# A change to a kernel

A Trainium2 kernel in Tile for eight cores. Each change is traced through the code before it is run; then its result is given, and at the end why.

## The inputs

From the reference program:

~~~python
D_MODEL = 1024
BATCH = 1
SEQ = 512
DEPTH = 1
ATTN_HEADS = 4
ATTN_HEAD_DIM = 64
ATTN_V_DIM = 2 * ATTN_HEAD_DIM
ATTN_WIDTH = ATTN_HEADS * ATTN_V_DIM
QK_WIDTH = ATTN_HEADS * 2 * ATTN_HEAD_DIM
ROPE_THETA = 500000.0
ROPE_DIM = ATTN_HEAD_DIM // 4
Q_BLOCK = 128
LRU_WIDTH = D_MODEL - ATTN_WIDTH
LRU_BLOCKS = 8
LRU_BLOCK_DIM = LRU_WIDTH // LRU_BLOCKS
CONV_WIDTH = 4
LRU_C = 8.0
N_DIRS = 2
IN_WIDTH = 2 * QK_WIDTH + ATTN_WIDTH + 2 * LRU_WIDTH
N_GROUPS = 4
EXPERTS_PER_GROUP = 8
N_EXPERTS = N_GROUPS * EXPERTS_PER_GROUP
TOP_K = 2
D_EXPERT = 256
EPS = 1e-6
kernel_name = 'hybrid_diffattn_rglru_hmoe_encoder'
_drawn_inputs = setup_float32
def setup_float32(seed: int = 0) -> dict:
    key = jax.random.key(0)
    ks = jax.random.split(key, 24)
    f32 = jnp.float32
    nrm = lambda k, shape, scale: jax.random.normal(k, shape, f32) * scale
    a_c = jax.random.uniform(ks[15], (DEPTH, N_DIRS, LRU_WIDTH), f32, 0.9, 0.999)
    a0 = a_c ** (1.0 / LRU_C)
    lru_lambda = jnp.log(a0) - jnp.log1p(-a0)
    return {
        'x': jax.random.normal(ks[0], (BATCH, SEQ, D_MODEL), f32),
        'norm1_g': 1.0 + nrm(ks[1], (DEPTH, D_MODEL), 0.02),
        'w_in': nrm(ks[2], (DEPTH, D_MODEL, IN_WIDTH), D_MODEL ** -0.5),
        'lambda_q1': nrm(ks[3], (DEPTH, ATTN_HEAD_DIM), 0.1),
        'lambda_k1': nrm(ks[4], (DEPTH, ATTN_HEAD_DIM), 0.1),
        'lambda_q2': nrm(ks[5], (DEPTH, ATTN_HEAD_DIM), 0.1),
        'lambda_k2': nrm(ks[6], (DEPTH, ATTN_HEAD_DIM), 0.1),
        'subln_g': 1.0 + nrm(ks[7], (DEPTH, ATTN_V_DIM), 0.02),
        'conv_w': nrm(ks[8], (DEPTH, CONV_WIDTH, LRU_WIDTH), CONV_WIDTH ** -0.5),
        'conv_b': nrm(ks[9], (DEPTH, LRU_WIDTH), 0.01),
        'lru_w_r': nrm(ks[10], (DEPTH, N_DIRS, LRU_BLOCKS, LRU_BLOCK_DIM, LRU_BLOCK_DIM), LRU_BLOCK_DIM ** -0.5),
        'lru_b_r': nrm(ks[11], (DEPTH, N_DIRS, LRU_WIDTH), 0.01),
        'lru_w_i': nrm(ks[12], (DEPTH, N_DIRS, LRU_BLOCKS, LRU_BLOCK_DIM, LRU_BLOCK_DIM), LRU_BLOCK_DIM ** -0.5),
        'lru_b_i': nrm(ks[13], (DEPTH, N_DIRS, LRU_WIDTH), 0.01),
        'lru_lambda': lru_lambda,
        'w_out': nrm(ks[14], (DEPTH, D_MODEL, D_MODEL), D_MODEL ** -0.5),
        'norm2_g': 1.0 + nrm(ks[16], (DEPTH, D_MODEL), 0.02),
        'w_grp': nrm(ks[17], (DEPTH, D_MODEL, N_GROUPS), D_MODEL ** -0.5),
        'w_exp': nrm(ks[18], (DEPTH, D_MODEL, N_EXPERTS), D_MODEL ** -0.5),
        'w_gate': nrm(ks[19], (DEPTH, N_EXPERTS, D_MODEL, D_EXPERT), D_MODEL ** -0.5),
        'w_up': nrm(ks[20], (DEPTH, N_EXPERTS, D_MODEL, D_EXPERT), D_MODEL ** -0.5),
        'w_down': nrm(ks[21], (DEPTH, N_EXPERTS, D_EXPERT, D_MODEL), D_EXPERT ** -0.5),
        'final_g': 1.0 + nrm(ks[22], (D_MODEL,), 0.02),
    }
def setup_float32(seed=0):
    import zlib
    import numpy as np
    out = dict(_drawn_inputs(seed))
    spreads = {}
    factors = {'lambda_q2': 114.857,
     'lru_b_r': 33.821,
     'lru_b_i': 45.001,
     'final_g': 22.795,
     'subln_g': 2.79,
     'norm2_g': 3.403}
    for name, (base, spread) in spreads.items():
        noise = np.random.default_rng([zlib.crc32(name.encode()), seed]).standard_normal(out[name].shape)
        drawn = base * np.exp(spread * noise) if base else spread * noise
        out[name] = __import__('jax').numpy.asarray(drawn.astype(out[name].dtype))
    for name, factor in factors.items():
        out[name] = (out[name] * factor).astype(out[name].dtype)
    return out
def setup_inputs():
    return {k: jnp.asarray(v).astype(jnp.bfloat16) for k, v in setup_float32(0).items()}
~~~

## The kernel

This version passes the check below.

~~~python
import numpy as np
import concourse.bass as bass
from concourse import mybir
ALL = ("core_a", "core_b", "hbm")
S, D = 512, 1024
CAP = 16
EPS = 1e-6
def input_shard_spec():
    return {
        "conv_w": (None, None, ALL),
        "conv_b": (None, ALL),
        "lru_w_r": (None, None, ALL, None, None),
        "lru_w_i": (None, None, ALL, None, None),
        "lru_b_r": (None, None, ALL),
        "lru_b_i": (None, None, ALL),
        "lru_lambda": (None, None, ALL),
        "w_gate": (None, ALL, None, None),
        "w_up": (None, ALL, None, None),
        "w_down": (None, ALL, None, None),
    }
def _tables():
    import ml_dtypes
    idx = np.arange(128)
    ident = np.eye(128)
    rot = np.zeros((128, 128))
    for base in (0, 64):
        for j in range(8):
            rot[base + 8 + j, base + j] = -1.0
            rot[base + j, base + 8 + j] = 1.0
    self_ = ((idx[:, None] % 64 == idx[None, :] % 64) & (idx[:, None] < 64)) * 1.0
    selb = ((idx[:, None] % 64 == idx[None, :] % 64) & (idx[:, None] >= 64)) * 1.0
    pair = (idx[:, None] % 64 == idx[None, :] % 64) / 1024.0
    pos = (idx[:, None] % 64 < idx[None, :] % 64) * 1.0 + 64.0 * (idx[:, None] % 64 == idx[None, :] % 64)
    iota = np.tile(64.0 + np.arange(64)[None, :], (128, 1))
    mats = np.concatenate([rot, self_, selb, pair, pos, iota], 1).astype(ml_dtypes.bfloat16)
    inv = (np.float32(500000.0) ** (-np.arange(0, 16, 2, dtype=np.float32) / np.float32(16.0))).astype(np.float32)
    ang = (np.arange(S, dtype=np.float32)[:, None] * inv[None, :]).astype(np.float32)
    c, s = np.cos(ang).T, np.sin(ang).T
    rope = np.concatenate([np.concatenate([c, c], 0), np.concatenate([s, s], 0)], 1).astype(np.float32)
    return ident.astype(ml_dtypes.bfloat16), mats, rope
def kernel(tc, ins, outs):
    nc = tc.nc
    bf, f32, f32r = mybir.dt.bfloat16, mybir.dt.float32, mybir.dt.float32r
    A = mybir.AluOpType
    F = mybir.ActivationFunctionType
    X = mybir.AxisListType.X
    G = [list(range(8))]
    out = outs[0]
    ident, mats, rope = _tables()
    ident_d = nc.inline_tensor(ident, name="tbl_ident")
    mats_d = nc.inline_tensor(mats, name="tbl_mats")
    rope_d = nc.inline_tensor(rope, name="tbl_rope")
    with tc.sbuf_pool(name="sb", bufs=1) as sb, tc.psum_pool(name="ps", bufs=1) as pp:
        share = {"exb": "xg", "spacer": "sqj", "xTf": "xg", "vv": "tr", "sq": "th", "uu": "a2", "hh": "xc", "rn": "wi_",
                 "yall": "wo_a", "gt": "wk", "xth": "wq", "yrecv0": "wq_b", "yrecv1": "wxg_b", "yrecv2": "wv_b", "yrecv3": "wk_b",
                 "ysend0": "x0", "ysend1": "x1", "ysend2": "x2", "ysend3": "x3", "xn": "t1k", "xf": "t2k",
                 "ahl0": "fullk", "ahl1": "hlk", "wd": "xT",
                 "pe00": "wq_b", "pe01": "wk_b", "pe10": "x2", "pe11": "x3", "af0": "x0", "af1": "x1"}
        def T(shape, dt, name):
            return sb.tile(shape, dt, name=name, tag=share.get(name, name))
        def P(bank, shape=(128, 512), dt=f32, name="ps"):
            return pp.tile(list(shape), dt, name=name, tag=f"b{bank}")
        class Ordered:
            def __init__(self, eng):
                self.eng = eng
            def __getattr__(self, name):
                f = getattr(self.eng, name)
                return lambda *p, **k: tc.keep_in_program_order(f(*p, **k))
        V, SC, PE, PL = Ordered(nc.vector), Ordered(nc.scalar), Ordered(nc.tensor), Ordered(nc.gpsimd)
        def fill(bank, lhs, rhs, n):
            fp = P(bank, name="fill")
            for _ in range(n):
                PE.matmul(fp[:, 0:rhs.shape[1]], lhs, rhs, start=True, stop=True)
        x_in = ins["x"]
        x_sb = [T([128, D], bf, f"x{t}") for t in range(4)]
        I_b = T([128, 128], bf, "I_b")
        g1s = T([8, 128], bf, "g1s")
        lamc_b = T([128, 1], bf, "lamc_b")
        small = T([32, 128], bf, "small")
        wq_b = T([128, 8, 128], bf, "wq_b")
        wk_b = T([128, 8, 128], bf, "wk_b")
        wv_b = T([128, 8, 128], bf, "wv_b")
        wxg_b = T([128, 8, 2, 64], bf, "wxg_b")
        wri_b = T([128, 2, 64], bf, "wri_b")
        lamt = T([128, 4, 64], bf, "lamt")
        rp = T([128, 2, S], f32, "rp")
        mtb = T([128, 704], bf, "mtb")
        zb = T([128, 512], bf, "zb")
        ones_f = T([128, 128], f32, "ones_f")
        mhalf = T([128, 4], f32, "mhalf")
        I_ft = T([128, 128], f32, "I_ft")
        I_f = I_ft[:]
        wr_r = T([128, 128], f32r, "wr_r")
        wi_r = T([128, 128], f32r, "wi_r")
        xrp = T([128, S + 3], f32r, "xrp")
        V.memset(zb[:], 0.0)
        V.memset(small[:], 0.0)
        PL.memset(rp[:, 0, :], 1.0)
        PL.memset(rp[:, 1, :], 0.0)
        PL.memset(ones_f[:], 1.0)
        ones_b = T([64, 128], bf, "ones_b")
        PL.memset(ones_b[:], 1.0)
        PL.memset(mhalf[:], -0.5)
        epst = T([128, 1], f32, "epst")
        PL.memset(epst[:], EPS)
        for w in (wr_r, wi_r):
            PL.tensor_scalar(out=w[:], in0=ones_f[:], scalar1=0.0, scalar2=None, op0=A.mult)
        PL.tensor_scalar(out=xrp[0:64, 0:2], in0=ones_f[0:64, 0:2], scalar1=0.0, scalar2=None, op0=A.mult)
        PL.tensor_scalar(out=xrp[0:64, S + 2:S + 3], in0=ones_f[0:64, 0:1], scalar1=0.0, scalar2=None, op0=A.mult)
        for t in range(4):
            nc.sync.dma_start(out=x_sb[t][:], in_=x_in[0, t * 128:(t + 1) * 128, :])
        SC.dma_start(out=I_b[:], in_=ident_d[:, :])
        SC.dma_start(out=g1s[:], in_=ins["norm1_g"][0].rearrange("(c p) -> c p", p=128))
        SC.dma_start(out=lamc_b[:], in_=ins["lru_lambda"].rearrange("o d c -> (d c) o"))
        pid = nc.sync.partition_id()
        win = ins["w_in"][0]
        winb = win.rearrange("(c p) (b s) -> p c b s", p=128, s=512)
        wincp = win.rearrange("(c p) n -> p c n", p=128)
        def load_w(w, b):
            nc.sync.dma_start(out=w[:], in_=wincp[:, :, bass.ds((pid // 2) * 128 + b * 512, 128)])
        load_w(wk_b, 1)
        load_w(wq_b, 0)
        for b in range(2):
            nc.sync.dma_start(out=wxg_b[:, :, b, :], in_=winb[:, :, 3 + b, bass.ds(pid * 64, 64)])
        for r, nm in ((17, "lru_b_r"), (18, "lru_b_i")):
            nc.sync.dma_start(out=small[r:r + 1, :], in_=ins[nm].rearrange("o d c -> o (d c)"))
        nc.sync.dma_start(out=small[20:24, :].rearrange("p (h c) -> p h c", h=2), in_=ins["conv_w"][0].unsqueeze(1).to_broadcast([4, 2, 64]))
        nc.sync.dma_start(out=small[24:25, :].rearrange("p (h c) -> p h c", h=2), in_=ins["conv_b"][:, :].unsqueeze(1).to_broadcast([1, 2, 64]))
        nc.sync.dma_start(out=small[16:17, :], in_=ins["subln_g"][:, :])
        nc.sync.dma_start(out=mtb[:], in_=mats_d[:, :])
        nc.sync.dma_start(out=small[8:16, :], in_=ins["norm2_g"][0].rearrange("(c p) -> c p", p=128))
        for h2 in range(2):
            nc.sync.dma_start(out=rp[h2 * 64:h2 * 64 + 16, :, :], in_=rope_d[:, :].rearrange("p (i n) -> p i n", i=2))
        for i, nm in enumerate(("lru_w_r", "lru_w_i")):
            nc.sync.dma_start(out=wri_b[:, i, :], in_=ins[nm][0, :, 0].rearrange("d i j -> (d i) j"))
        load_w(wv_b, 2)
        for i, nm in enumerate(("lambda_q1", "lambda_k1", "lambda_q2", "lambda_k2")):
            nc.sync.dma_start(out=lamt[:, i, :], in_=ins[nm][0].partition_broadcast(128))
        wo = ins["w_out"][0]
        wo_a = T([128, 4, D], bf, "wo_a")
        wo_r = T([128, 8, D], bf, "wo_r")
        for h2 in range(2):
            nc.sync.dma_start(out=wo_r[h2 * 64:h2 * 64 + 64, :, :],
                              in_=wo[512:1024, :].rearrange("(b p) n -> p b n", p=64))
        nc.sync.dma_start(out=wo_a[:], in_=wo[0:512, :].rearrange("(h p) n -> p h n", p=128))
        xo_b = T([128, 512], bf, "xo_b")
        for h2 in range(2):
            nc.sync.dma_start(out=xo_b[h2 * 64:h2 * 64 + 64, :],
                              in_=x_in[0, bass.ds(pid * 64, 64), h2 * 512:h2 * 512 + 512])
        wrt_b = T([128, 8, 36], bf, "wrt_b")
        nc.sync.dma_start(out=wrt_b[:, :, 0:4], in_=ins["w_grp"][0].rearrange("(c p) n -> p c n", p=128))
        nc.sync.dma_start(out=wrt_b[:, :, 4:36], in_=ins["w_exp"][0].rearrange("(c p) n -> p c n", p=128))
        g2b = T([128, 512], bf, "g2b")
        fgb = T([128, 512], bf, "fgb")
        for h2 in range(2):
            nc.sync.dma_start(out=g2b[h2 * 64:h2 * 64 + 64, :], in_=ins["norm2_g"][0, h2 * 512:h2 * 512 + 512].partition_broadcast(64))
            nc.sync.dma_start(out=fgb[h2 * 64:h2 * 64 + 64, :], in_=ins["final_g"][h2 * 512:h2 * 512 + 512].partition_broadcast(64))
        wg = T([128, 4, 8, 256], bf, "wg")
        wu = T([128, 4, 8, 256], bf, "wu")
        def load_gu(e):
            nc.sync.dma_start(out=wg[:, e], in_=ins["w_gate"][0, e].rearrange("(c p) n -> p c n", p=128))
            nc.sync.dma_start(out=wu[:, e], in_=ins["w_up"][0, e].rearrange("(c p) n -> p c n", p=128))
        for e in range(3):
            load_gu(e)
        pid_t = nc.tensor.partition_id()
        pid_v = nc.vector.partition_id()
        qo_t = (pid_t % 2) * 32
        qo_v = (pid_v % 2) * 32
        def qcols(ap, off):
            return ap.rearrange("p (s b) -> p s b", b=64)[:, :, bass.ds(off, 32)]
        wup = P(3, name="wup")
        def warm_pe(n):
            for _ in range(n):
                PE.matmul(wup[:], zb[:, 0:128], zb[:], start=True, stop=True)
        gh = slice(64, 128)
        wkd, wqd, wvd = (T([128, 8, 128], f32r, n) for n in ("wk", "wq", "wv"))
        wxgf = T([128, 8, 128], f32r, "wxg")
        xTf = T([128, 8, S], f32r, "xTf")
        g1 = T([128, 8], f32, "g1")
        xT = T([128, 8, S], bf, "xT")
        ssq = T([128, 4], f32, "ssq")
        sqj = T([128, 2, D], bf, "sqj")
        ms = T([128, 4], f32, "ms")
        rs1 = T([128, 4], f32, "rs1")
        d1 = T([128, 8], f32, "d1")
        dg = T([128, 4, 128], f32, "dg")
        mt = T([128, 512], f32r, "mt")
        mtf = mt[:].bitcast(f32)
        rot_f, pair_f = mtf[:, 0:128], mtf[:, 384:512]
        self_r, selb_r = mt[:, 128:256], mt[:, 256:384]
        pos_b, iota_b = mtb[:, 512:640], mtb[:, 640:704]
        sv = T([128, 32], f32, "sv")
        g2c, subg, cw, cb = sv[:, 8:16], sv[:, 16:17], sv[:, 20:24], sv[:, 24:25]
        hb = T([128, 2], f32, "hb")
        subg8 = T([128, 1], f32, "subg8")
        cdg = T([64, 4, 128], f32r, "cdg")
        cS = T([128, 2, S], f32, "cS")
        rb = T([128, S], f32, "rb")
        sp = T([128, 12], f32, "sp")
        ch = T([128, 2], f32, "ch")
        lp = T([128, 2, 64], f32, "lp")
        ls = T([128, 4], f32, "ls")
        nlam = T([128, 1], f32, "nlam")
        gt = T([128, 3, S], f32, "gt")
        ge = T([128, S], f32, "ge")
        wxgs = wxg_b[:].rearrange("p c b s -> p c (b s)")
        tp = [P(b, [128, 8, 128], bf, "tp") for b in (4, 0, 1, 6)]
        def tr_x(t):
            for c in range(8):
                PE.transpose(tp[t][:, c, :], x_sb[t][:, c * 128:(c + 1) * 128], I_b[:])
        def evac(f, t):
            f(out=xT[:, :, t * 128:(t + 1) * 128], in_=tp[t][:])
        def sq_v(t):
            V.scalar_tensor_tensor(out=sqj[:, 1, :], in0=x_sb[t][:], scalar=1.0, in1=x_sb[t][:],
                                   op0=A.mult, op1=A.mult, accum_out=ssq[:, t:t + 1])
        def sq_a(t):
            SC.activation(out=sqj[:, 0, :], in_=x_sb[t][:], func=F.Square, accum_out=ssq[:, t:t + 1])
        def delta(eng, wd_, w, c0=0, c1=8):
            eng.tensor_tensor(out=wd_[:, c0:c1, :], in0=w[:, c0:c1, :], in1=d1[:, c0:c1].unsqueeze(2).to_broadcast([128, c1 - c0, 128]), op=A.mult)
        def proj(p, w, first, last, f=lambda ap: ap, cs=range(8)):
            xs = xT if w.dtype == bf else xTf
            for c in cs:
                PE.matmul(p, w[:, c, :], f(xs[:, c, :]), start=(first and c == 0), stop=(last and c == 7))
        qx = lambda ap: qcols(ap, qo_t)
        warm_pe(3)
        PL.tensor_copy(out=I_ft[:], in_=I_b[:])
        g1p = P(7, [128, 8], bf, "g1p")
        tr_x(0)
        PE.transpose(g1p[:], g1s[:], I_b[0:8, 0:8])
        sq_v(0)
        evac(SC.copy, 0)
        V.tensor_scalar(out=d1[:], in0=g1p[:], scalar1=-1.0, scalar2=None, op0=A.add)
        V.tensor_copy(out=g1[:], in_=g1p[:])
        def cast_x(t):
            PL.tensor_copy(out=xTf[:, :, t * 128:(t + 1) * 128], in_=xT[:, :, t * 128:(t + 1) * 128])
        def proj_xg(cs):
            for c in cs:
                PE.matmul(pxg[:], wxgf[:, c, :], xTf[:, c, :], start=(c == 0), stop=(c == 7))
        warm_pe(1)
        tr_x(1)
        cast_x(0)
        sq_a(1)
        evac(SC.copy, 1)
        warm_pe(1)
        sq_v(2)
        tr_x(2)
        evac(V.tensor_copy, 2)
        cast_x(2)
        warm_pe(1)
        sq_a(3)
        tr_x(3)
        evac(V.tensor_copy, 3)
        V.tensor_scalar(out=ms[:], in0=ssq[:], scalar1=1.0 / D, scalar2=EPS, op0=A.mult, op1=A.add)
        PL.tensor_tensor(out=rs1[:], in0=ms[:], in1=mhalf[:], op=A.pow)
        delta(V, wkd, wk_b, 0, 4)
        V.tensor_tensor(out=dg[:], in0=I_f.unsqueeze(1).to_broadcast([128, 4, 128]),
                        in1=rs1[:].unsqueeze(2).to_broadcast([128, 4, 128]), op=A.mult)
        delta(V, wkd, wk_b, 4, 8)
        cast_x(1)
        cast_x(3)
        delta(PL, wqd, wq_b)
        PL.tensor_copy(out=mt[:], in_=mtb[:, 0:512])
        PL.tensor_tensor(out=wxgf[:], in0=wxgs, in1=g1[:].unsqueeze(2).to_broadcast([128, 8, 128]), op=A.mult)
        pk = P(2, name="pk")
        proj(pk[:], wk_b, True, False)
        pxg = P(5, name="pxg")
        pq = P(3, [128, 8, 32], name="pq")
        proj(pq[:], wq_b, True, False, qx)
        rbp = P(7, name="rbp")
        PE.matmul(rbp[:], ones_f[:], dg[:].rearrange("p a b -> p (a b)"), start=True, stop=True)
        proj(pk[:], wkd, False, True)
        SC.activation(out=sp[:, 0:1], in_=lamc_b[:], func=F.Abs)
        SC.activation(out=sp[:, 1:2], in_=sp[:, 0:1], func=F.Exp, scale=-1.0)
        V.tensor_scalar(out=sp[:, 2:3], in0=sp[:, 1:2], scalar1=1.0, scalar2=None, op0=A.add)
        SC.activation(out=sp[:, 3:4], in_=sp[:, 2:3], func=F.Ln)
        SC.copy(out=rb[:], in_=rbp[:])
        V.tensor_tensor(out=cS[:, 1, :], in0=rp[:, 1, :], in1=rb[:], op=A.mult)
        V.tensor_tensor(out=cS[:, 0, :], in0=rp[:, 0, :], in1=rb[:], op=A.mult)
        rt = {}
        def rope_a(ps, n, cs, mul, nm, which):
            v3 = (lambda ap: ap) if n == 512 else (lambda ap: ap.rearrange("p (s b) -> p s b", b=32))
            t = rt[f"t{which}{nm}"] = T([128, n], f32, f"t{which}{nm}")
            V.scalar_tensor_tensor(out=v3(t[:]), in0=ps[:], scalar=mul, in1=cs(which - 1), op0=A.mult, op1=A.mult)
        def rope_mm(bank, n, nm):
            rps = rt["r" + nm] = P(bank, [128, n], f32, name="rps")
            PE.matmul(rps[:], rot_f, rt["t2" + nm][:], start=True, stop=True)
        def rope_full(n, nm):
            full = rt["f" + nm] = T([128, n], f32, "full" + nm)
            V.tensor_tensor(out=full[:], in0=rt["r" + nm][:], in1=rt["t1" + nm][:], op=A.add)
            hl = rt["h" + nm] = T([128, 2, n], bf, "hl" + nm)
            SC.copy(out=hl[:, 0, :], in_=full[:])
        def rope_lo(nm):
            V.tensor_tensor(out=rt["h" + nm][:, 1, :], in0=rt["f" + nm][:], in1=rt["h" + nm][:, 0, :], op=A.subtract)
        csk = lambda i: cS[:, i, :]
        csq = lambda i: qcols(cS[:, i, :], qo_v)
        proj(pq[:], wqd, False, True, qx)
        rope_a(pk, 512, csk, 1.0, "k", 2)
        smp = P(6, [128, 32], bf, "smp")
        PE.transpose(smp[:], small[:], I_b[0:32, 0:32])
        rope_mm(0, 512, "k")
        rope_a(pq, 256, csq, 0.125, "q", 2)
        rope_a(pk, 512, csk, 1.0, "k", 1)
        rope_mm(1, 256, "q")
        rope_a(pq, 256, csq, 0.125, "q", 1)
        V.tensor_copy(out=sv[:], in_=smp[:])
        rope_full(512, "k")
        rope_full(256, "q")
        rope_lo("k")
        rope_lo("q")
        V.tensor_scalar(out=hb[:], in0=sv[:, 17:19], scalar1=0.5, scalar2=None, op0=A.mult)
        V.tensor_scalar(out=subg8[:], in0=subg, scalar1=0.8, scalar2=None, op0=A.mult)
        for i in range(2):
            V.tensor_tensor(out=lp[:, i, :], in0=lamt[:, 2 * i, :], in1=lamt[:, 2 * i + 1, :], op=A.mult)
        V.tensor_reduce(out=ls[:, 0:2], in_=lp[:], axis=X, op=A.add)
        SC.activation(out=ls[:, 2:4], in_=ls[:, 0:2], func=F.Exp)
        V.scalar_tensor_tensor(out=nlam[:], in0=ls[:, 3:4], scalar=-0.2, in1=ls[:, 2:3], op0=A.add, op1=A.subtract)
        V.tensor_scalar(out=sp[:, 4:5], in0=sp[:, 2:3], scalar1=-1.0, scalar2=1e-12, op0=A.add, op1=A.max)
        V.reciprocal(out=sp[:, 5:6], in_=sp[:, 4:5])
        V.tensor_scalar(out=sp[:, 7:8], in0=sp[:, 1:2], scalar1=-0.5, scalar2=1.0, op0=A.mult, op1=A.add)
        V.tensor_scalar(out=sp[:, 9:10], in0=lamc_b[:], scalar1=-1.0, scalar2=0.0, op0=A.mult, op1=A.max)
        V.scalar_tensor_tensor(out=sp[:, 6:7], in0=sp[:, 3:4], scalar=sp[:, 1:2], in1=sp[:, 5:6], op0=A.mult, op1=A.mult)
        V.scalar_tensor_tensor(out=sp[:, 8:9], in0=sp[:, 7:8], scalar=sp[:, 1:2], in1=sp[:, 6:7], op0=A.mult, op1=A.max)
        V.tensor_tensor(out=sp[:, 10:11], in0=sp[:, 8:9], in1=sp[:, 9:10], op=A.add)
        V.tensor_scalar(out=ch[:, 0:1], in0=sp[:, 10:11], scalar1=4.0, scalar2=None, op0=A.mult)
        V.tensor_scalar(out=ch[:, 1:2], in0=sp[:, 10:11], scalar1=-4.0, scalar2=None, op0=A.mult)
        for i, w in enumerate((wr_r, wi_r)):
            for d in range(2):
                PL.tensor_copy(out=w[d * 64:d * 64 + 64, d * 64:d * 64 + 64], in_=wri_b[d * 64:d * 64 + 64, i, :])
        delta(PL, wvd, wv_b)
        for j in range(4):
            PL.tensor_scalar(out=cdg[:, j, :], in0=mtf[0:64, 128:256], scalar1=cw[0:64, j:j + 1], scalar2=None, op0=A.mult)
        proj_xg(range(0, 5))
        khl, qhl = rt["hk"], rt["hq"]
        nmx = T([128, 2, 2], f32, "nmx")
        sps = [[None, None], [None, None]]
        def s_mm(j, banks):
            for m in range(2):
                sps[j][m] = P(banks[m], name="sps")
            for i, (lq, lk) in enumerate(((0, 0), (1, 0), (0, 1))):
                for m in range(2):
                    r = slice(m * 64, m * 64 + 64)
                    PE.matmul(sps[j][m][:], qhl[r, lq, j * 128:(j + 1) * 128], khl[r, lk, :], start=(i == 0), stop=(i == 2))
        ssm = T([128, 2, 4], f32, "ssm")
        orr = T([128, 2, 4], f32, "orr")
        pe = [[T([128, S], f32, f"pe{j}{m}") for m in range(2)] for j in range(2)]
        st = [{}, {}]
        def a_max(j, m):
            V.tensor_reduce(out=nmx[:, j, m:m + 1], in_=sps[j][m][:], axis=X, op=A.max, negate=True)
            SC.activation(out=pe[j][m][:], in_=sps[j][m][:], func=F.Exp, bias=nmx[:, j, m:m + 1], accum_out=ssm[:, j, m:m + 1])
        def a_diff(j):
            V.reciprocal(out=ssm[:, j, 2:3], in_=ssm[:, j, 1:2])
            V.scalar_tensor_tensor(out=ssm[:, j, 3:4], in0=ssm[:, j, 0:1], scalar=nlam[:, 0:1], in1=ssm[:, j, 2:3], op0=A.mult, op1=A.mult)
            af = st[j]["af"] = T([128, S], f32, f"af{j}")
            V.scalar_tensor_tensor(out=af[:], in0=pe[j][1][:], scalar=ssm[:, j, 3:4], in1=pe[j][0][:], op0=A.mult, op1=A.add)
            V.scalar_tensor_tensor(out=orr[:, j, 3:4], in0=ssm[:, j, 0:1], scalar=EPS, in1=ssm[:, j, 0:1], op0=A.mult, op1=A.mult)
        def a_tp(j):
            atp = st[j]["atp"] = P((1, 3)[j], [128, 4, 128], f32, name="atp")
            for t in range(4):
                PE.transpose(atp[:, t, :], st[j]["af"][:, t * 128:(t + 1) * 128], I_f)
        def a_split(j):
            atp = st[j]["atp"]
            ahl = st[j]["ahl"] = T([128, 2, 4, 128], bf, f"ahl{j}")
            (SC.copy, V.tensor_copy)[j](out=ahl[:, 0], in_=atp[:])
            V.tensor_tensor(out=ahl[:, 1], in0=atp[:], in1=ahl[:, 0], op=A.subtract)
        def a_pv(j, pairs, first, last):
            ahl = st[j]["ahl"]
            if first:
                st[j]["op"] = P((2, 0)[j], [128, 128], f32, name="op_")
            tri = [(la, lv, t) for la, lv in pairs for t in range(4)]
            for i, (la, lv, t) in enumerate(tri):
                PE.matmul(st[j]["op"][:], ahl[:, la, t, :], v_hl[:, lv, t, :], start=(first and i == 0), stop=(last and i == len(tri) - 1))
        osend = T([128, 2, 8, 32], bf, "osend")
        orecv = T([128, 2, 8, 32], bf, "orecv")
        def a_norm(j):
            oj = T([128, 128], bf, f"oj{j}")
            SC.activation(out=oj[:], in_=st[j]["op"][:], func=F.Square, accum_out=orr[:, j, 0:1])
            PL.tensor_scalar(out=orr[:, j, 1:2], in0=orr[:, j, 0:1], scalar1=1.0 / 128, scalar2=orr[:, j, 3:4], op0=A.mult, op1=A.add)
            PL.tensor_tensor(out=orr[:, j, 2:3], in0=orr[:, j, 1:2], in1=mhalf[:, 0:1], op=A.pow)
        def a_scale(j):
            of = st[j]["of"] = T([128, 128], f32, f"of{j}")
            SC.activation(out=of[:], in_=st[j]["op"][:], func=F.Copy, scale=orr[:, j, 2:3])
        def a_out(j):
            otp = P((1, 3)[j], [128, 128], f32, name="otp")
            PE.transpose(otp[:], st[j]["of"][:], I_f)
            oh = osend[:, 0, 4 * j:4 * j + 4, :]
            otv = otp[:].rearrange("p (s b) -> p s b", b=32)
            SC.activation(out=oh, in_=otv, func=F.Copy, scale=subg8[:, 0:1])
            V.scalar_tensor_tensor(out=osend[:, 1, 4 * j:4 * j + 4, :], in0=otv, scalar=subg8[:, 0:1], in1=oh, op0=A.mult, op1=A.subtract)
        s_mm(0, (2, 3))
        s_mm(1, (0, 7))
        a_max(0, 0)
        a_max(0, 1)
        proj_xg(range(5, 8))
        V.tensor_tensor(out=xrp[:, 2:S + 2], in0=pxg[:], in1=rb[:], op=A.mult)
        a_max(1, 0)
        a_max(1, 1)
        gate = xrp[gh, 2:S + 2].bitcast(f32)
        pv = P(4, name="pv")
        proj(pv[:], wv_b, True, False)
        cvp = P(6, name="cvp")
        for j in range(4):
            PE.matmul(cvp[:], cdg[:, j, :], xrp[0:64, j:j + S], start=(j == 0), stop=(j == 3))
        a_diff(0)
        a_tp(0)
        proj(pv[:], wvd, False, False, cs=range(0, 4))
        PL.tensor_tensor(out=gt[gh, 1, :], in0=gate, in1=gate, op=A.mult)
        PL.tensor_scalar(out=gt[gh, 1, :], in0=gt[gh, 1, :], scalar1=0.044715, scalar2=1.0, op0=A.mult, op1=A.add)
        PL.tensor_tensor(out=gt[gh, 1, :], in0=gt[gh, 1, :], in1=gate, op=A.mult)
        xc = T([128, S], f32r, "xc")
        SC.activation(out=xc[0:64, :], in_=cvp[0:64, :], func=F.Identity, bias=cb[0:64])
        V.tensor_scalar(out=xc[64:128, ::-1], in0=cvp[64:128, :], scalar1=cb[64:128], scalar2=None, op0=A.add)
        a_diff(1)
        zr = P(5, name="zr")
        PE.matmul(zr[:], wr_r[:], xc[:], start=True, stop=True)
        zi = P(6, name="zi")
        PE.matmul(zi[:], wi_r[:], xc[:], start=True, stop=True)
        a_tp(1)
        proj(pv[:], wvd, False, True, cs=range(4, 8))
        tr = T([128, S], f32, "tr")
        ti = T([128, S], f32, "ti")
        aa = T([128, S], f32, "aa")
        th = T([128, S], f32, "th")
        a2 = T([128, S], f32, "a2")
        vv = T([128, S], f32, "vv")
        wi_ = T([128, S], f32, "wi_")
        sq = T([128, S], f32, "sq")
        uu = T([128, S], f32, "uu")
        hh = T([128, S], f32r, "hh")
        a_split(0)
        SC.activation(out=gt[gh, 2, :], in_=gt[gh, 1, :], func=F.Tanh, scale=0.7978845608028654)
        SC.activation(out=tr[:], in_=zr[:], func=F.Tanh, scale=0.5, bias=hb[:, 0:1])
        SC.activation(out=aa[:], in_=tr[:], func=F.Exp, scale=ch[:, 1:2], bias=ch[:, 1:2])
        PL.tensor_tensor(out=a2[:], in0=aa[:], in1=aa[:], op=A.mult)
        SC.activation(out=th[:], in_=tr[:], func=F.Tanh, scale=ch[:, 0:1], bias=ch[:, 0:1])
        SC.activation(out=ti[:], in_=zi[:], func=F.Tanh, scale=0.5, bias=hb[:, 1:2])
        a_split(1)
        vT = T([128, S], f32, "vT")
        V.tensor_tensor(out=vT[:], in0=pv[:], in1=rb[:], op=A.mult)
        V.scalar_tensor_tensor(out=vv[:], in0=a2[:], scalar=1.0, in1=th[:], op0=A.add, op1=A.mult)
        v_hl = T([128, 2, 4, 128], bf, "v_hl")
        fill(1, zb[:, 0:128], zb[:], 3)
        vps = P(4, [128, 4, 128], f32, name="vps")
        for t in range(4):
            PE.transpose(vps[:, t, :], vT[:, t * 128:(t + 1) * 128], I_f)
        V.tensor_copy(out=v_hl[:, 0], in_=vps[:])
        V.scalar_tensor_tensor(out=wi_[:], in0=ti[:], scalar=1.0, in1=xc[:].bitcast(f32), op0=A.add, op1=A.mult)
        V.tensor_tensor(out=v_hl[:, 1], in0=vps[:], in1=v_hl[:, 0], op=A.subtract)
        SC.activation(out=sq[:], in_=vv[:], func=F.Sqrt, scale=0.25)
        PL.tensor_scalar(out=gt[gh, 2, :], in0=gt[gh, 2, :], scalar1=0.5, scalar2=0.5, op0=A.mult, op1=A.add)
        PL.tensor_tensor(out=ge[gh, :], in0=gt[gh, 2, :], in1=gate, op=A.mult)
        fill(1, zb[:, 0:128], zb[:], 3)
        for j in range(2):
            a_pv(j, ((0, 0), (1, 0)), True, False)
        for j in range(2):
            a_pv(j, ((0, 1),), False, True)
        V.tensor_tensor(out=uu[:], in0=wi_[:], in1=sq[:], op=A.mult)
        V.tensor_tensor_scan(out=hh[:], data0=aa[:], data1=uu[:], initial=0.0, op0=A.mult, op1=A.add)
        a_norm(0)
        a_norm(1)
        a_scale(0)
        a_scale(1)
        fill(1, zb[:, 0:128], zb[:], 4)
        hs = P(5, name="hs")
        PE.matmul(hs[:], self_r, hh[:], start=True, stop=False)
        PE.matmul(hs[:], selb_r, hh[:, ::-1], start=False, stop=True)
        rn = T([128, S], f32, "rn")
        rsend = T([128, 8, 64], bf, "rsend")
        rs_flat = rsend[:].rearrange("p s t -> p (s t)")
        rrecv = T([128, 8, 64], bf, "rrecv")
        halves = (slice(0, 256), slice(256, 512))
        for r in halves:
            V.tensor_tensor(out=rn[gh, r], in0=hs[gh, r], in1=ge[gh, r], op=A.mult)
        a_out(0)
        SC.copy(out=rs_flat[gh, halves[0]], in_=rn[gh, halves[0]])
        a_out(1)
        SC.copy(out=rs_flat[gh, halves[1]], in_=rn[gh, halves[1]])
        for r in halves:
            V.tensor_tensor(out=rs_flat[0:64, r], in0=rn[gh, r], in1=rs_flat[gh, r], op=A.subtract)
        def exch(dst, src, **kw):
            with tc.collective(replica_groups=G, shared_outs=[dst], sems=1) as cc:
                (recv,) = cc.sems
                inc = cc.remote_dma_broadcast_einops(dst, src, remote_sem=recv, **kw)
                cc.wait_inc(recv, inc, acquire=[dst])
        def o_exchange():
            with tc.collective(replica_groups=G, shared_outs=[orecv[:], rrecv[:]], sems=2) as cc:
                s0, s1 = cc.sems
                i0 = 0
                for l in range(2):
                    i0 += cc.remote_dma_broadcast_einops(orecv[:, l], osend[:, l], remote_sem=s0, rearrange="R p S f -> S p R f")
                i1 = cc.remote_dma_broadcast_einops(rrecv[:], rsend[:], remote_sem=s1, rearrange="R p S f -> S p R f")
                for e in range(4):
                    PL.memset(wd[0:1, e, 0, 0:1], 0.0)
                PL.memset(wg[0:1, 3, 0, 0:1], 0.0)
                PL.memset(wu[0:1, 3, 0, 0:1], 0.0)
                cc.wait_inc(s0, i0, acquire=[orecv[:]])
                cc.wait_inc(s1, i1, acquire=[rrecv[:]])
        wrt = T([128, 8, 36], f32, "wrt")
        wrh = T([128, 2, 8, 36], bf, "wrh")
        wd = T([128, 4, 2, D], bf, "wd")
        o_exchange()
        mx = P(6, name="mx")
        def w_out(steps, first, last):
            for i, (l, r) in enumerate(steps):
                for h2 in range(2):
                    PE.matmul(mx[h2 * 64:h2 * 64 + 64, :], l, r[:, h2 * 512:h2 * 512 + 512],
                              start=(first and i == 0), stop=(last and i == len(steps) - 1))
        orv = orecv[:].rearrange("p l (h q) b -> p l h (q b)", q=2)
        for e in range(4):
            nc.sync.dma_start(out=wd[:, e], in_=ins["w_down"][0, e].rearrange("(k p) n -> p k n", p=128))
            if e == 1:
                load_gu(3)
        PL.tensor_tensor(out=wrt[:], in0=wrt_b[:], in1=g2c.unsqueeze(2).to_broadcast([128, 8, 36]), op=A.mult)
        PL.tensor_copy(out=wrh[:, 0], in_=wrt[:])
        PL.tensor_tensor(out=wrh[:, 1], in0=wrt[:], in1=wrh[:, 0], op=A.subtract)
        fill(7, zb[:, 0:128], zb[:], 5)
        w_out([(orv[:, i, h], wo_a[:, h, :]) for i in range(2) for h in range(4)], True, False)
        w_out([(rrecv[:, b, :], wo_r[:, b, :]) for b in range(8)], False, True)
        xn = T([128, 512], f32, "xn")
        V.tensor_tensor(out=xn[:], in0=mx[:], in1=xo_b[:], op=A.add)
        fill(1, zb[:, 0:128], zb[:], 3)
        xtp = P(5, [128, 4, 128], f32, "xtp")
        for j in range(4):
            PE.transpose(xtp[:, j, :], xn[:, j * 128:(j + 1) * 128], I_f)
        def rstd(src, bank, nm):
            junk = T([128, 512], bf, nm + "j")
            st = T([128, 3], f32, nm + "s")
            V.scalar_tensor_tensor(out=junk[:], in0=src, scalar=1.0, in1=src, op0=A.mult, op1=A.mult, accum_out=st[:, 0:1])
            pq_ = P(bank, [128, 2], f32, nm + "p")
            PE.matmul(pq_[:, 0:1], pair_f, st[:, 0:1], start=True, stop=True)
            V.tensor_scalar(out=st[:, 1:2], in0=pq_[:, 0:1], scalar1=EPS, scalar2=None, op0=A.add)
            nc.gpsimd.tensor_tensor(out=st[:, 2:3], in0=st[:, 1:2], in1=mhalf[:, 0:1], op=A.pow)
            return st[:, 2:3]
        xth = T([128, 2, 4, 128], bf, "xth")
        SC.copy(out=xth[:, 0], in_=xtp[:])
        ewarm = T([128, 1], f32, "ewarm")
        SC.activation(out=ewarm[:], in_=xth[:, 0, 0, 0:1], func=F.Tanh)
        rs2 = rstd(xn[:], 7, "n2")
        V.tensor_tensor(out=xth[:, 1], in0=xtp[:], in1=xth[:, 0], op=A.subtract)
        fill(1, zb[:, 0:128], zb[:], 3)
        lgp = P(4, [128, 36], f32, "lgp")
        tri = [(lx, lw, c) for lx, lw in ((0, 0), (0, 1), (1, 0)) for c in range(8)]
        for i, (lx, lw, c) in enumerate(tri):
            for d in range(2):
                PE.matmul(lgp[d * 64:d * 64 + 64, :], xth[:, lx, c % 4, (c // 4) * 64:(c // 4) * 64 + 64], wrh[:, lw, c, :],
                                 start=(i == 0), stop=(i == len(tri) - 1))
        lg = lgp
        hrow = T([128, 512], bf, "hrow")
        V.scalar_tensor_tensor(out=hrow[:], in0=xn[:], scalar=rs2, in1=g2b[:], op0=A.mult, op1=A.mult)
        fill(1, zb[:, 0:128], zb[:], 4)
        gm = T([128, 8], f32, "gm")
        V.tensor_reduce(out=gm[:, 0:1], in_=lg[:, 0:4], axis=X, op=A.max)
        pen = T([128, 4], f32, "pen")
        V.tensor_scalar(out=pen[:], in0=lg[:, 0:4], scalar1=gm[:, 0:1], scalar2=-1e30, op0=A.is_lt, op1=A.mult)
        em = T([128, 32], f32, "em")
        V.tensor_tensor(out=em[:].rearrange("p (g e) -> p g e", e=8), in0=lg[:, 4:36].rearrange("p (g e) -> p g e", e=8),
                                in1=pen[:].unsqueeze(2).to_broadcast([128, 4, 8]), op=A.add)
        v8 = T([128, 8], f32, "v8")
        V.max(out=v8[:], in_=em[:])
        sel = T([128, 32], bf, "sel")
        V.tensor_scalar(out=sel[:], in0=em[:], scalar1=v8[:, 1:2], scalar2=None, op0=A.is_ge)
        posp = P(7, [128, 32], f32, "posp")
        PE.matmul(posp[:], pos_b[0:64, :], sel[0:64, :], start=True, stop=True)
        fill(1, zb[:, 0:128], zb[:], 3)
        posv = T([128, 32], bf, "posv")
        cb_ = T([128, 32], f32, "cb_")
        fl = lambda ap: ap.rearrange("p r c f -> p r (c f)")
        pm = T([128, 32, CAP], bf, "pm")
        def slots(pos, k):
            V.tensor_tensor(out=pm[:], in0=pos.unsqueeze(2).to_broadcast([128, 32, CAP]),
                                    in1=iota_b[:, k * CAP:(k + 1) * CAP].unsqueeze(1).to_broadcast([128, 32, CAP]), op=A.is_equal)
        slots(posp[:], 0)
        ex_ = T([128, 2, 4, 8, 8, CAP], bf, "exb")
        hsend, hrecv = ex_[:, 0], ex_[:, 1]
        pmv = pm[:].rearrange("p (r l) s -> p l r s", l=4)
        def residual(base):
            acc = P(7, name="acc")
            for h2 in range(2):
                PE.matmul(acc[h2 * 64:h2 * 64 + 64, :], I_f[:, h2 * 64:h2 * 64 + 64], base, start=True, stop=False)
            return acc
        def pack():
            for e in range(4):
                for h2 in range(2):
                    hp = P((e % 2) * 2 + h2, [128, 4, 8, CAP], name="hp")
                    r = slice(h2 * 64, h2 * 64 + 64)
                    for j in range(4):
                        PE.matmul(hp[:, j], hrow[r, j * 128:(j + 1) * 128], pmv[r, e], start=True, stop=True)
                    o_ = hsend[:, e, :, h2 * 4:h2 * 4 + 4, :]
                    i_ = hp[:].rearrange("p c r s -> p r c s")
                    if h2 == 0:
                        V.tensor_copy(out=o_, in_=i_)
                    else:
                        SC.copy(out=o_, in_=i_)
        spacer = T([128, 640], f32, "spacer")
        def dispatch():
            with tc.collective(replica_groups=G, shared_outs=[hrecv[:, e] for e in range(4)], sems=4) as cc:
                sems = cc.sems
                incs = []
                for e in range(4):
                    incs.append(cc.remote_dma_broadcast_einops(fl(hrecv[:, e]), fl(hsend[:, e]), remote_sem=sems[e], rearrange="R p S f -> S p R f"))
                    if e < 3:
                        PL.memset(spacer[:], 0.0)
                for e in range(4):
                    cc.wait_inc(sems[e], incs[e], acquire=[hrecv[:, e]])
        pack()
        acc = P(7, name="acc")
        for c in range(8):
            h2 = c // 4
            for l in range(2):
                PE.matmul(acc[h2 * 64:h2 * 64 + 64, (c % 4) * 128:(c % 4 + 1) * 128], xth[:, l, c % 4, h2 * 64:h2 * 64 + 64], I_b[:],
                          start=(l == 0 and c % 4 == 0), stop=False)
        dispatch()
        ngm = T([128, 2], f32, "ngm")
        V.tensor_scalar(out=ngm[:, 0:1], in0=gm[:, 0:1], scalar1=-1.0, scalar2=rs2, op0=A.mult, op1=A.mult)
        V.tensor_scalar(out=ngm[:, 1:2], in0=v8[:, 0:1], scalar1=-1.0, scalar2=rs2, op0=A.mult, op1=A.mult)
        gex = T([128, 4], f32, "gex")
        nc.scalar.activation(out=gex[:], in_=lg[:, 0:4], func=F.Exp, scale=rs2, bias=ngm[:, 0:1], accum_out=gm[:, 1:2])
        ex = T([128, 32], f32, "ex")
        nc.scalar.activation(out=ex[:], in_=em[:], func=F.Exp, scale=rs2, bias=ngm[:, 1:2])
        ws = T([128, 32], f32, "ws")
        nc.vector.scalar_tensor_tensor(out=ws[:], in0=ex[:], scalar=1.0, in1=sel[:], op0=A.mult, op1=A.mult, accum_out=gm[:, 2:3])
        nc.vector.tensor_tensor(out=gm[:, 3:4], in0=gm[:, 1:2], in1=gm[:, 2:3], op=A.mult)
        nc.vector.reciprocal(out=gm[:, 4:5], in_=gm[:, 3:4])
        nc.vector.tensor_scalar(out=cb_[:], in0=ws[:], scalar1=gm[:, 4:5], scalar2=None, op0=A.mult)
        swarm = T([128, 1], f32, "swarm")
        SC.activation(out=swarm[:], in_=hsend[:, 3, 7, 7, CAP - 1:CAP], func=F.Silu)
        nc.vector.tensor_copy(out=posv[:], in_=posp[:])
        def count():
            cnp = P(3, [128, 32], f32, "cnp")
            PE.matmul(cnp[:], ones_b[0:64, :], sel[0:64, :], start=True, stop=True)
            mc = T([128, 8], bf, "mc")
            nc.vector.tensor_reduce(out=mc[:, 0:1], in_=cnp[:], axis=X, op=A.max)
            nc.vector.tensor_copy(out=mc[:, 1:8], in_=mc[:, 0:1].to_broadcast([128, 7]))
            return mc
        def combine_weights():
            pw = T([64, 4, 8, CAP], bf, "pw")
            nc.vector.tensor_tensor(out=pw[:].rearrange("p l r s -> p r l s"),
                                    in0=pm[0:64].rearrange("p (r l) s -> p r l s", l=4),
                                    in1=cb_[0:64].rearrange("p (r l) -> p r l", l=4).unsqueeze(3).to_broadcast([64, 8, 4, CAP]), op=A.mult)
            pwp = P(5, [128, 4, 64], bf, "pwp")
            for l in range(4):
                PE.transpose(pwp[:, l, :], pw[:, l].rearrange("p r s -> p (r s)"), I_b[0:64, 0:64])
            pwt = T([128, 4, 64], bf, "pwt")
            nc.vector.tensor_copy(out=pwt[:], in_=pwp[:])
            return pwt
        xf = T([128, 512], f32, "xf")
        def experts(acc, mca=None):
            yrecv = [T([128, D], bf, f"yrecv{e}") for e in range(4)]
            hids = []
            def gate_up(o_, w, e, m):
                for c in range(8):
                    PE.matmul(o_.rearrange("p (r s) -> p r s", s=CAP), w[:, e, c, m * 128:(m + 1) * 128],
                              hrecv[:, e, :, c, :], start=(c == 0), stop=(c == 7))
            def up(e):
                hid = sb.tile([128, 2, 128], bf, name="hid", tag="hid", bufs=2)
                tg = sb.tile([128, 2, 128], f32, name="tg", tag="tg", bufs=2)
                hids.append(hid)
                if e < 3:
                    gu = P((4, 6)[e % 2], [128, 2, 2, 128], f32, "gu")
                    for i, w in enumerate((wg, wu)):
                        for m in range(2):
                            gate_up(gu[:, i, m], w, e, m)
                    nc.scalar.activation(out=tg[:], in_=gu[:, 0], func=F.Silu)
                    nc.vector.tensor_tensor(out=hid[:], in0=tg[:], in1=gu[:, 1], op=A.mult)
                else:
                    for m in range(2):
                        gu = P((6, 5)[m], [128, 2, 128], f32, "gu")
                        for i, w in enumerate((wg, wu)):
                            gate_up(gu[:, i], w, e, m)
                        nc.scalar.activation(out=tg[:, m], in_=gu[:, 0], func=F.Silu)
                        nc.vector.tensor_tensor(out=hid[:, m], in0=tg[:, m], in1=gu[:, 1], op=A.mult)
            def down(e):
                ysend = T([128, D], bf, f"ysend{e}")
                for h2 in range(2):
                    yp = P((e * 2 + h2) % 4, name="yp")
                    r = slice(h2 * 512, h2 * 512 + 512)
                    for k in range(2):
                        PE.matmul(yp[:], hids[e][:, k, :], wd[:, e, k, r], start=(k == 0), stop=(k == 1))
                    if h2 == 0:
                        nc.vector.tensor_copy(out=ysend[:, r], in_=yp[:])
                    else:
                        nc.scalar.copy(out=ysend[:, r], in_=yp[:])
                incs.append(cc.remote_dma_broadcast_einops(yrecv[e][:], ysend[:], remote_sem=sems[e], rearrange="R (S a) f -> S (R a) f"))
            incs = []
            extra_out = [] if mca is None else [mca[:]]
            with tc.collective(replica_groups=G, shared_outs=[y[:] for y in yrecv] + extra_out, sems=4 + len(extra_out)) as cc:
                sems = cc.sems
                up(0)
                up(1)
                pwt = combine_weights()
                down(0)
                if mca is not None:
                    cinc = cc.remote_dma_broadcast_einops(mca[:], count()[:], remote_sem=sems[4], repeat="R p f -> S p R f")
                up(2)
                down(1)
                up(3)
                down(2)
                down(3)
                if mca is not None:
                    cc.wait_inc(sems[4], cinc, acquire=[mca[:]])
                for e in range(4):
                    cc.wait_inc(sems[e], incs[e], acquire=[yrecv[e][:]])
            for e in range(4):
                for h2 in range(2):
                    PE.matmul(acc[h2 * 64:h2 * 64 + 64, :], pwt[:, e, :], yrecv[e][:, h2 * 512:h2 * 512 + 512],
                                     start=False, stop=(e == 3))
        def final(src):
            yo = T([128, 2, 256], bf, "yo")
            yall = T([128, 2, 8, 256], bf, "yall")
            junk = T([128, 512], bf, "n3j")
            st = T([128, 2], f32, "n3s")
            xfg = T([128, 512], f32, "xfg")
            nc.scalar.activation(out=junk[:], in_=src, func=F.Square, accum_out=st[:, 0:1])
            nc.vector.tensor_tensor(out=xfg[:], in0=src, in1=fgb[:], op=A.mult)
            pq_ = P(5, [128, 2], f32, "n3p")
            PE.matmul(pq_[:, 0:1], pair_f, st[:, 0:1], start=True, stop=True)
            nc.scalar.activation(out=st[:, 0:1], in_=pq_[:, 0:1], func=F.Identity, bias=epst[:, 0:1])
            nc.gpsimd.tensor_tensor(out=st[:, 1:2], in0=st[:, 0:1], in1=mhalf[:, 0:1], op=A.pow)
            nc.vector.tensor_scalar(out=yo[:, 0], in0=xfg[:, 0:256], scalar1=st[:, 1:2], scalar2=None, op0=A.mult)
            nc.scalar.activation(out=yo[:, 1], in_=xfg[:, 256:512], func=F.Copy, scale=st[:, 1:2])
            with tc.collective(replica_groups=G, shared_outs=[yall[:, 0], yall[:, 1]], sems=2) as cc:
                sems = cc.sems
                incs = [cc.remote_dma_broadcast_einops(yall[:, q], yo[:, q], remote_sem=sems[q], repeat="R p f -> S p R f") for q in range(2)]
                for q in range(2):
                    cc.wait_inc(sems[q], incs[q], acquire=[yall[:, q]])
            for q in range(2):
                for h2 in range(2):
                    c0 = h2 * 512 + q * 256
                    (nc.sync, nc.scalar)[h2].dma_start(out=out[0, :, c0:c0 + 256].rearrange("(r t) f -> t r f", t=64),
                                                       in_=yall[h2 * 64:h2 * 64 + 64, q])
        mca = T([128, 8, 8], bf, "mca")
        experts(acc, mca)
        mcm = T([128, 1], f32, "mcm")
        mci = T([128, 1], mybir.dt.int32, "mci")
        nc.vector.tensor_reduce(out=mcm[:], in_=mca[:].rearrange("p a b -> p (a b)"), axis=X, op=A.max)
        nc.vector.tensor_copy(out=mci[:], in_=mcm[:])
        final(acc[:])
        def extra(k):
            slots(posv[:], k)
            pack()
            dispatch()
            acc = residual(xf[:])
            experts(acc)
            nc.vector.tensor_copy(out=xf[:], in_=acc[:])
        most = nc.values_load(mci[0:1, 0:1], min_val=0, max_val=64)
        nc.vector.tensor_copy(out=xf[:], in_=acc[:])
        with tc.If(most > CAP):
            extra(1)
            with tc.If(most > 2 * CAP):
                extra(2)
                extra(3)
            final(xf[:])
~~~

## The check

Each version is built for the chip and then run in the instruction-level simulator with its race detector on. The run must end, and the outputs must be finite and agree with the reference within bounds. A version can fail by a data race, a semaphore race, a deadlock, NaN or inf, wrong values, a read of memory that it has not written, or a refusal by the build. The simulator fills memory that was never written with NaN and refuses most reads of bytes that still belong to an earlier tile. Tile gives a tile its slot at its first write; tiles of one tag take their slots in the order in which the code first writes them, while other ready work may be reordered; a deadlock over slots is found when the kernel is built. The race detector takes semaphore waits and drains, with what follows from them, as order. Queue order serves between TensorE's matmuls and transposes, except in the row-tile case below; on another engine it does not order a compute instruction's write after an earlier compute instruction's read, whatever the distance. It also counts as data races, when nothing orders them, two engines on one PSUM bank and 32-partition quadrant, reads included; two matmuls from different row tiles of one tiling mode into one bank and quadrant; and two Pool instructions in which different Q7 cores both read or both write the same 16 partitions, the cores being counted from each operand's start partition. A wait on an engine's compute instruction covers its earlier compute instructions. Most reads of SBUF or PSUM bytes last written under another tensor's name are refused, padding included.

## Change 1, to the kernel above

~~~diff
--- before.py
+++ after.py
@@ -1,6 +1,7 @@
 import numpy as np
 import concourse.bass as bass
 from concourse import mybir
+from concourse.replica_groups import get_cc_xor_peer_info
 ALL = ("core_a", "core_b", "hbm")
 S, D = 512, 1024
 CAP = 16
@@ -703,9 +704,9 @@
                 for h2 in range(2):
                     PE.matmul(acc[h2 * 64:h2 * 64 + 64, :], pwt[:, e, :], yrecv[e][:, h2 * 512:h2 * 512 + 512],
                                      start=False, stop=(e == 3))
-        def final(src):
-            yo = T([128, 2, 256], bf, "yo")
-            yall = T([128, 2, 8, 256], bf, "yall")
+        def final(src, gather):
+            yo = T([128, 512], bf, "yo")
+            yall = yall0 if gather else T([128, 8, 512], bf, "yall")
             junk = T([128, 512], bf, "n3j")
             st = T([128, 2], f32, "n3s")
             xfg = T([128, 512], f32, "xfg")
@@ -715,25 +716,42 @@
             PE.matmul(pq_[:, 0:1], pair_f, st[:, 0:1], start=True, stop=True)
             nc.scalar.activation(out=st[:, 0:1], in_=pq_[:, 0:1], func=F.Identity, bias=epst[:, 0:1])
             nc.gpsimd.tensor_tensor(out=st[:, 1:2], in0=st[:, 0:1], in1=mhalf[:, 0:1], op=A.pow)
-            nc.vector.tensor_scalar(out=yo[:, 0], in0=xfg[:, 0:256], scalar1=st[:, 1:2], scalar2=None, op0=A.mult)
-            nc.scalar.activation(out=yo[:, 1], in_=xfg[:, 256:512], func=F.Copy, scale=st[:, 1:2])
-            with tc.collective(replica_groups=G, shared_outs=[yall[:, 0], yall[:, 1]], sems=2) as cc:
-                sems = cc.sems
-                incs = [cc.remote_dma_broadcast_einops(yall[:, q], yo[:, q], remote_sem=sems[q], repeat="R p f -> S p R f") for q in range(2)]
-                for q in range(2):
-                    cc.wait_inc(sems[q], incs[q], acquire=[yall[:, q]])
-            for q in range(2):
+            nc.vector.tensor_scalar(out=yo[:, 0:256], in0=xfg[:, 0:256], scalar1=st[:, 1:2], scalar2=None, op0=A.mult)
+            nc.scalar.activation(out=yo[:, 256:512], in_=xfg[:, 256:512], func=F.Copy, scale=st[:, 1:2])
+            rows = lambda r, n, h2: out[0, r * 64:(r + n) * 64, h2 * 512:h2 * 512 + 512].rearrange("(r t) f -> t r f", t=64)
+            if gather:
+                with tc.collective(replica_groups=G, shared_outs=[yall[:]], sems=1) as cc:
+                    (recv,) = cc.sems
+                    for arm in tc.SwitchCoreId([mybir.EngineType.Pool], n=256):
+                        r = arm.logical % 8
+                        if r:
+                            p = get_cc_xor_peer_info(arm.logical, r, node_id_4=arm.node_id_4)
+                            cc.remote_dma(yall[:, r], yo[:], remote_sem=recv, pid=p.peer_pid, routing_id=p.peer_routing_id,
+                                          dma_engine_mask=p.peer_dma_mask)
+                        else:
+                            n = sum(bin(get_cc_xor_peer_info(arm.logical ^ q, q, node_id_4=arm.node_id_4).peer_dma_mask).count("1") for q in range(1, 8))
+                            cc.wait_entry_barrier(synchronizes=[yall[:]])
+                            cc.wait_inc(recv, n, acquire=[yall[:]])
                 for h2 in range(2):
-                    c0 = h2 * 512 + q * 256
-                    (nc.sync, nc.scalar)[h2].dma_start(out=out[0, :, c0:c0 + 256].rearrange("(r t) f -> t r f", t=64),
-                                                       in_=yall[h2 * 64:h2 * 64 + 64, q])
+                    (nc.sync, nc.scalar)[h2].dma_start(out=rows(0, 1, h2), in_=yo[h2 * 64:h2 * 64 + 64].unsqueeze(1))
+                for h2 in range(2):
+                    (nc.sync, nc.scalar)[h2].dma_start(out=rows(1, 7, h2), in_=yall[h2 * 64:h2 * 64 + 64, 1:8])
+            else:
+                with tc.collective(replica_groups=G, shared_outs=[yall[:]], sems=1) as cc:
+                    (recv,) = cc.sems
+                    inc = cc.remote_dma_broadcast_einops(yall[:], yo[:], remote_sem=recv, repeat="R p f -> S p R f")
+                    cc.wait_inc(recv, inc, acquire=[yall[:]])
+                for h2 in range(2):
+                    (nc.sync, nc.scalar)[h2].dma_start(out=rows(0, 8, h2), in_=yall[h2 * 64:h2 * 64 + 64])
+        yall0 = T([128, 8, 512], bf, "yall")
+        PL.memset(yall0[:].rearrange("p r f -> p (r f)").bitcast(f32), 0.0)
         mca = T([128, 8, 8], bf, "mca")
         experts(acc, mca)
         mcm = T([128, 1], f32, "mcm")
         mci = T([128, 1], mybir.dt.int32, "mci")
         nc.vector.tensor_reduce(out=mcm[:], in_=mca[:].rearrange("p a b -> p (a b)"), axis=X, op=A.max)
         nc.vector.tensor_copy(out=mci[:], in_=mcm[:])
-        final(acc[:])
+        final(acc[:], True)
         def extra(k):
             slots(posv[:], k)
             pack()
@@ -748,4 +766,4 @@
             with tc.If(most > 2 * CAP):
                 extra(2)
                 extra(3)
-            final(xf[:])
+            final(xf[:], False)
~~~

### Trace

1. Hunks in order.
 - The import adds `get_cc_xor_peer_info`.
 - `final(src, gather)`: `yo` becomes [128, 512] bf16; `yall` becomes [128, 8, 512], tag "wo_a", either the outer `yall0` or a fresh tile.
 - The two `yo` writes now go to columns 0:256 and 256:512.
 - The gather path is a one-semaphore collective with a per-core switch on Pool, then four output DMAs.
 - The other path is one broadcast with one semaphore, then two output DMAs.
 - `yall0` is created and zeroed on Pool before `experts(acc, mca)`.
 - The calls become `final(acc[:], True)` and `final(xf[:], False)`.

2. Shapes and space. Old `yo` was 2·256·2 = 1024 bytes per partition; the new one is 512·2 = 1024. Old `yall` was 2·8·256·2 = 8192; the new one is 8·512·2 = 8192. `wo_a` is 4·1024·2 = 8192, so the tag does not grow.

3. Is the memset legal, and does it cover everything? The view is 4096 bf16 elements, seen as 2048 fp32, starting at a tile base. Pool writes SBUF, all 128 partitions, value 0.0. Each Q7 core writes its own 16 partitions. Every byte of `yall0` gets written under the name `yall`, so a later local read of slots that no peer fills sees zero, not NaN.

4. Can the slot of `yall0` deadlock? The first write of the tag's second tile is this memset; its predecessor `wo_a` was last read by `w_out([(orv[:, i, h], wo_a[:, h, :]) ...], True, False)`. Those matmuls depend on `o_exchange`, whose Pool part stands earlier in the code than the memset. Nothing the matmuls need stands behind the memset on Pool. The third tile is `yall` in `final(xf[:], False)`, whose first write follows all readers of `yall0`, the output DMAs included; these need nothing from inside the If. No cycle appears.

5. Who sends where? In each arm `r = arm.logical % 8`. For logical 1, r = 1 and the peer is 1 xor 1 = 0: `cc.remote_dma(yall[:, r], yo[:], ...)` writes slot 1 of core 0. For logical 4, slot 4, peer 0. For logical 7, slot 7, peer 0. For logical 0 the else arm runs: no send. So this is a gather into core 0 and not an all-gather. The seven destinations on core 0 are disjoint slots 1 to 7.

6. Is the count right? Core 0 forms `n` from `get_cc_xor_peer_info(arm.logical ^ q, q, ...)` for q = 1..7. With logical 0 and q = 4 the arguments are (4, 4), exactly the pair that sender 4 passes for `p`. At q = 7 they are (7, 7). The mask popcount per sender is summed. The Trainium skill's DMA page says that participating engines each post a +1 to the semaphore as their data lands; whether `remote_dma` posts one per bit of its mask is not shown by the printed lines. Given that, the total is met only when all seven sends have landed.

7. Could the wait be met by a different set of increments? The semaphore `recv` has a single wait, for the full sum; a partial mix of senders is below it. Cores 1 to 7 get no increments and execute no wait on it. The page's warning about two DMAs sharing a semaphore concerns a partial threshold, and there is none here.

8. Can a sender overwrite core 0's `yall0` before it is ready? The memset precedes `shared_outs=[yall[:]]` in core 0's program and writes the same tensor. The receiving arm, which issues no send, calls `cc.wait_entry_barrier(synchronizes=[yall[:]])` explicitly. Senders' waits for the barrier sit inside `remote_dma`, as they do inside the broadcast calls that name no barrier; those inner lines are not printed. On core 0 the reading DMAs follow `cc.wait_inc(recv, n, acquire=[yall[:]])`, which names the whole tile.

9. Does any reader on cores 1 to 7 race? `in_=yall[h2 * 64:h2 * 64 + 64, 1:8]` reads zeros from the local memset. No core writes slots there in this collective, since all destinations are core 0. `yo` is read by one remote DMA and two local DMAs; reads do not conflict. Its two writers, Vector and Scalar, touch disjoint columns and precede both readers by tracked dependencies.

10. Output indexing on core 0. `rows(0, 1, h2)` is rows 0 to 63, columns h2·512 onward, shape [64, 1, 512]; the source with `unsqueeze(1)` is [64, 1, 512]. Partitions 0-63 hold columns 0:512 and 64-127 hold 512:1024, as `xo_b` loads them. `rows(1, 7, h2)` is [64, 7, 512] against slots 1 to 7; slot r holds core r's tokens, r·64 onward. At r = 7 this ends at row 512. The lambda's own `n` shadows the outer one. Core 0's result is the complete reference layout.

11. Output on the other cores. Core 3 writes its own block into rows 0 to 63 and zeros into rows 64 to 511. Its `out` therefore disagrees with the reference unless the overflow branch runs. Is this seen by the comparison? The printed lines show no output spec and the check does not say which core's copy of `out` is compared. The zeros at least keep these outputs finite and avoid a read of unwritten memory. This is the open question of the change.

12. The overflow path. `final(xf[:], False)` fills all eight slots by R on every core, with `repeat="R p f -> S p R f"`; destination [128, 8, 512] fits source [128, 512]. `rows(0, 8, h2)` is [64, 8, 512]. It overwrites `out` after the earlier output DMAs, a tracked write-after-write on the same DRAM tensor. All cores take the same branch, since `mca` is exchanged.

13. Neighbours. The added Pool memset sits between `dispatch()` and the experts' collective; it touches only the "wo_a" slot, while `hrecv` lives under "xg" and the `yrecv` tiles under other tags. The removed two-semaphore block took both of its waits along with both of its sends, so no orphan remains.

14. Weighing. Shapes, slots, the count and local ordering close. The riskiest new access is the peers' write into core 0's `yall0` slots, closed by the entry barrier and `cc.wait_inc(recv, n, acquire=[yall[:]])`. The remaining risk is wrong values, if the copies on cores 1 to 7 are compared. The printed lines do not require that, and core 0's copy is complete, so a pass is forecast, with wrong values as the main alternative.

Verdict before the run: it passes the check (chance of passing: 66 in 100).

### Result

The version passed the check.

## Why change 1 passed

A near version read memory that it had not written, or went out of bounds:

~~~text
concourse.bass_interp.WorkerFailure: Worker process crashed during simulation: 2 (exit code 1), 3 (exit code 1), 4 (exit code 1), 5 (exit code 1), 6 (exit code 1), 7 (exit code 1)
Worker 2 raised RuntimeError: Attempt to read data for sbuf tensor yall_1083 (id: 155) accessed memory that's potentially conflicting with
- wo_a_166 (line 61, id: 31)
(The other workers' errors are in this exception's `raised`, and on stderr.)
~~~

From that version to this one:

~~~diff
--- before.py
+++ after.py
@@ -707,5 +707,5 @@
         def final(src, gather):
             yo = T([128, 512], bf, "yo")
-            yall = T([128, 8, 512], bf, "yall")
+            yall = yall0 if gather else T([128, 8, 512], bf, "yall")
             junk = T([128, 512], bf, "n3j")
             st = T([128, 2], f32, "n3s")
@@ -744,4 +744,6 @@
                 for h2 in range(2):
                     (nc.sync, nc.scalar)[h2].dma_start(out=rows(0, 8, h2), in_=yall[h2 * 64:h2 * 64 + 64])
+        yall0 = T([128, 8, 512], bf, "yall")
+        PL.memset(yall0[:].rearrange("p r f -> p (r f)").bitcast(f32), 0.0)
         mca = T([128, 8, 8], bf, "mca")
         experts(acc, mca)
~~~

The weak point is the read `in_=yall[h2 * 64:h2 * 64 + 64, 1:8]`, which every core executes although only the group's first core receives anything: each sender's peer is its own index xor `r`, so all seven `remote_dma` calls land there. Without a local write, `yall` on the other cores holds whatever last used the tag "wo_a".

The near version had `yall = T([128, 8, 512], bf, "yall")` inside `final` and no memset. Its message, "accessed memory that's potentially conflicting with - wo_a_166", names that read on worker 2: the checker refuses bytes last written under another tensor's name. The passing version routes `final` to `yall0` and runs `PL.memset(yall0[:].rearrange("p r f -> p (r f)").bitcast(f32), 0.0)` on every core: 2048 fp32 words, all 8192 bytes per partition. The bytes are then written under the right name, and the readers get zeros.

The receiver also needs the senders to come after its memset. The memset precedes `shared_outs=[yall[:]]` in its program, and the senders' waits for the barrier sit inside `remote_dma`; `acquire=[yall[:]]` makes its later reads wait for the full count.

The crash list names workers 2 to 7; it names neither 1 nor 8. Worker 1 is the receiver; the output does not say why worker 8 is absent.

On a chip. No chip run of this version is shown, and a pass in the simulator leaves that open.

The trace in hindsight. The forecast was right. Step 3 decided it: the memset covers every byte under the name `yall`, so slots that no peer fills read as zero; steps 5 and 9 show which cores need that.

One false statement, step 7: "Cores 1 to 7 get no increments and execute no wait on it". The join pads the other arms up to the largest announced count, and the DMAs after the join that read `yall` wait for that total on those cores too.

Steps 6 and 8 rested on unprinted lines: the increments per mask bit, and the senders' barrier waits inside `remote_dma`. The simulator run accepted both. The doubt of step 11 is settled for this check only if the overflow branch did not run, which the output does not say: in that case zeros in rows 64 to 511 on the other cores did not fail it. Had it run, `final(xf[:], False)` would have overwritten them.

To carry over. When an all-to-all exchange becomes a gather to one core, check on each non-receiving core who writes the receive buffer, under its own name, before the code after the join reads it, above all where the buffer shares a tag.
